# A change to a kernel

A Trainium2 kernel in raw Bass. Each change is traced through the code before it is run; then its result is given, and at the end why.

## The inputs

From the reference program:

~~~python
D_MODEL = 1024
BATCH = 1
SEQ = 256
DEPTH = 2
GRID_W = 64
CTX_LEN = 256
N_BRANCH = 4
BR_W = 512
A_HEADS = 4
A_DQK = 64
A_DV = 2 * A_DQK
A_QBLOCK = 128
ROPE_BASE = 10000.0
HY_W = BR_W
HY_ORDER = 2
HY_SHORT = 3
HY_BANDS = 16
HY_EMB = 1 + 2 * HY_BANDS
HY_HID = 64
HY_MIN_DECAY = math.log(1e-2) / 1.5
HY_MAX_DECAY = math.log(1e-2) / 0.3
FN_W = BR_W
FN_GROUPS = 4
DN_HEADS = 4
DN_DK = 128
DN_DV = 128
DN_SHORT = 3
DN_CHUNK = 64
D_FF = 4 * D_MODEL
EPS = 1e-6
OFF_AQ = 0
OFF_AK = OFF_AQ + A_HEADS * 2 * A_DQK
OFF_AV = OFF_AK + A_HEADS * 2 * A_DQK
OFF_HY = OFF_AV + A_HEADS * A_DV
OFF_FN = OFF_HY + (HY_ORDER + 1) * HY_W
OFF_DN = OFF_FN + FN_W
OFF_DZ = OFF_DN + DN_HEADS * (2 * DN_DK + DN_DV)
OFF_DA = OFF_DZ + DN_HEADS * DN_DV
OFF_DB = OFF_DA + 2 * DN_HEADS
N_IN = OFF_DB + 2 * DN_HEADS
kernel_name = 'hybrid_diffattn_hyena_fnet_gdn_dit'
F32 = jnp.float32
~~~

The reference program's inputs, by name, type and shape:

~~~text
x: float32 [1, 256, 1024]
c: float32 [1, 1024]
ctx: float32 [1, 256, 1024]
c_ctx: float32 [1024]
w_ada: float32 [2, 1024, 6144]
b_ada: float32 [2, 6144]
norm1: float32 [2, 1024]
norm2: float32 [2, 1024]
w_in: float32 [2, 1024, 5648]
attn_qk_gain: float32 [2, 2, 64]
attn_lambda: float32 [2, 4, 64]
attn_subln: float32 [2, 128]
hy_conv: float32 [2, 3, 1536]
hy_w1: float32 [2, 33, 64]
hy_b1: float32 [2, 64]
hy_freq: float32 [2, 2, 64]
hy_w2: float32 [2, 64, 64]
hy_b2: float32 [2, 64]
hy_w3: float32 [2, 64, 2048]
hy_bias: float32 [2, 2, 512]
dn_conv: float32 [2, 3, 1536]
dn_a_log: float32 [2, 2, 4]
dn_dt_bias: float32 [2, 2, 4]
dn_norm: float32 [2, 128]
w_gate: float32 [2, 4, 1024, 1024]
w_branch: float32 [2, 4, 512, 1024]
w_o: float32 [2, 1024, 1024]
w_mlp1: float32 [2, 1024, 4096]
w_mlp2: float32 [2, 4096, 1024]
~~~

## The kernel

This version passes the check below. Parts that the changes do not touch are left out, as marked.

~~~python
import math
from contextlib import ExitStack
import numpy as np
import concourse.bass as bass
from concourse import mybir
F32 = mybir.dt.float32
F32R = mybir.dt.float32r
ALU = mybir.AluOpType
ACT = mybir.ActivationFunctionType
AX = mybir.AxisListType.X
P = 128
D = 1024
KD = D // P
L = 256
T = 2 * L
# ... lines 16 to 25 left out
STRIP = 256
KS = 4
RAW = 4
# ... lines 29 to 34 left out
def constant_table():
# ... lines 36 to 85 left out
    tt = np.linspace(0.0, 1.0, L, dtype=np.float32)[:, None].astype(np.float64)
# ... lines 87 to 92 left out
    back = dec.copy()
# ... lines 94 to 96 left out
def build(nc, x, c, ctx, c_ctx, w_ada, b_ada, norm1, norm2, w_in, attn_qk_gain, attn_lambda, attn_subln,
# ... lines 98 to 100 left out
    with es:
        def sb(name, shape):
            return es.enter_context(nc.sbuf_tensor(name, shape, F32))
        def sem(name):
            return es.enter_context(nc.semaphore(name))
        tab = sb("tab", [P, table.shape[1]])
        xT = sb("xT", [P, KD, T])
        raw = sb("raw", [P, RAW, KS, STRIP])
# ... lines 109 to 115 stand in the diff
        wab = sb("wab", [P, KD, 16])
        vecs = sb("vecs", [P, 2 * 64 + P + P + 256 + 8 + 8])
        qkgain = vecs[:, 0:128]
        subln = vecs[:, 128:256]
        dnnorm = vecs[:, 256:384]
        lamv = vecs[:, 384:640]
        alog = vecs[:, 640:648]
        dtb = vecs[:, 648:656]
        small = sb("small", [P, 704])
        csil = sb("csil", [P, KD, 2])
        def sbr(name, shape):
            return es.enter_context(nc.sbuf_tensor(name, shape, F32R))
# ... lines 128 to 133 stand in the diff
        bigr = sbr("bigr", [P, BIG])
        y = big[:, 0:N_BRANCH * HEADS * T].rearrange("p (n h t) -> p n h t", n=N_BRANCH, h=HEADS)
        ARENA0 = N_BRANCH * HEADS * T
        ARENA = BIG - ARENA0
        arena = big[:, ARENA0:BIG]
        arena_r = bigr[:, ARENA0:BIG]
        def carve(*shapes, at=0, arena=arena):
# ... lines 141 to 179 left out
        HYB = dict(zip(("z0", "z1", "K", "cb", "inv", "zt", "bias", "u"),
# ... lines 181 to 189 left out
        y_hl, acc_hl = carve((2, HEADS, T), (2, KD, T), at=6144, arena=arena_r)
        a_hl = carve((2, DFF // P // 2, T), arena=arena_r)
        outs = carve((2, D))
        gv = small[:, 0:32].rearrange("p (t e) -> p t e", t=NT)
        def sm(a, n=32):
            return small[:, a:a + n]
        G_, BETA, GC, EGC, ETOT, EDL, BEG, SC = 0, 32, 64, 160, 192, 224, 256, 288
        O_STAT, QK_STAT, LAM, MAXC, SUMC, HYC = 416, 448, 560, 580, 600, 620
        MT = [[0, 1, 2, 3], [1, 0, 3, 2]]
        COPIES = ["dIT", "A2", "B2", "A4", "A8", "V0", "Y0", "V1", "Y1", "V2", "Y2", "vn"]
        NC_ = len(COPIES)
# ... lines 201 to 226 left out
        vecs_loaded = sem("vecs_loaded")
        hyw_loaded = sem("hyw_loaded")
        fnw_loaded = sem("fnw_loaded")
        strip_loaded = [sem(f"strip_loaded{i}") for i in range(RAW)]
        unit_done = sem("unit_done")
        unit_free = [sem(f"unit_free{b}") for b in range(UNITS)]
        filled = sem("filled")
        work_free = [sem(f"work_free{b}") for b in range(WORK)]
        act_step, dve_step, pool_step = sem("act_step"), sem("dve_step"), sem("pool_step")
        act_left, dve_left, pool_left = sem("act_left"), sem("dve_left"), sem("pool_left")
        names = ("cols_ready cT_ready mod_ready sq_ready sum_taken rstd_ready h_ready x_ready x_added gate_cols "
                 "g_ready decays_ready block_conv block_silu block_sq block_rstd block_normed block_tok "
# ... lines 239 to 245 stand in the diff
        SD = {n: [sem(f"{n}{d}") for d in range(2)] for n in dnames}
        counts = {}
        def link(eng, ins, s):
            k = (str(eng.engine), s.name)
            counts[k] = counts.get(k, 0) + 1
            ins.then_inc(s, 1)
            eng.wait_ge(s, counts[k])
        def signals(eng, ins, s):
            k = (str(eng.engine), s.name)
            counts[k] = counts.get(k, 0) + 1
            ins.then_inc(s, 1)
# ... lines 257 to 268 left out
        def by_columns(w, off, n):
            return [w[512 * kh:512 * (kh + 1), off + STRIP * s:off + STRIP * (s + 1)]
                    .rearrange("(k p) n -> p k n", p=P) for s in range(n // STRIP) for kh in range(2)]
        PAIRS = [(0, 1), (1,)]
        MODGROUPS = 6 * D // STRIP
        def add_mods(li):
            for g in range(MODGROUPS):
                add(("mod", g), li, by_columns(w_ada[li], STRIP * g, STRIP), [1, 1], 1)
        add_mods(0)
        for li in range(DEPTH):
# ... lines 279 to 306 left out
        def _(pe):
# ... lines 308 to 317 left out
            def strip():
                n = n_strip[0]
                n_strip[0] += 1
                pe.wait_ge(S["lo_ready"], n + 1)
# ... lines 322 to 328 left out
            def mm(o_, a, b, start=True, stop=True):
                return nc.tensor.matmul(o_, a, b, start=start, stop=stop)
            def mm3(o_, a, b, first, last, shared=False):
                for i, (p_, q_) in enumerate(((0, 0), (1, 0), (0, 1))):
                    m = nc.tensor.matmul(o_, a(p_), b(q_), start=first and i == 0, stop=last and i == 2,
                                         skip_group_check=shared)
                return m
# ... lines 336 to 371 left out
            def mod_group(li, g):
                assert first_strip[("mod", g), li] == n_strip[0]
# ... lines 374 to 376 left out
                for kh in range(2):
                    w = strip()
                    for k in range(KS):
                        m = mm3(bank[0:2, 0:STRIP], lambda p_: chl[:, p_, KS * kh + k, :], lambda q_: w[:, q_, k, :],
                                kh + k == 0, kh == 1 and k == KS - 1)
                    m.then_inc(unit_done, 1)
            def mod_turn(li, g):
                pe.wait_ge(S["modrow_ready"], li * MODGROUPS + g + 1)
                b = fill(("mod", li, g))
                for i in range(2):
                    m = nc.tensor.transpose(b[:, 2 * i:2 * i + 2], modrow[0:2, i * P:(i + 1) * P], ident[0:2, 0:2])
# ... lines 388 to 392 left out
            def start_():
                for li in range(DEPTH):
# ... lines 395 to 398 left out
                    nc.tensor.transpose(b[:, 0:100], rows[0:100, 0, :], ident[0:100, 0:100])
                    n = 52 if li == 0 else 36
                    nc.tensor.transpose(b[:, 128:128 + n], rows[0:n, 1, :], ident[0:n, 0:n]).then_inc(filled, 1)
                pe.wait_ge(x_loaded, 32)
                for k in range(KD):
                    b = fill(("x", k))
                    turn(b, [stage[:, m, k * P:(k + 1) * P] for m in range(NT)]).then_inc(filled, 1)
                pe.wait_ge(S["clo_ready"], 1)
# ... lines 407 to 409 left out
            def norm(li, which):
                tk = toks(li) if which else slice(0, T)
                n = 2 * li + which
                b = fill(("ms", li, which))
                for k in range(KD):
                    pe.wait_ge(S["sq_ready"], KD * n + k + 1)
                    m = mm(b[:, tk], ones, tmp[:, k % 2, tk], k == 0, k == KD - 1)
                    if k < KD - 1:
                        m.then_inc(S["sum_taken"], 1)
                m.then_inc(filled, 1)
            def dn(li):
# ... lines 421 to 431 stand in the diff
                b = fill(("gcum", li))
                bt = b[:, 0:32].rearrange("p (t e) -> p t e", t=NT)
                for d in range(2):
                    mm(bt[:, :, 4 * d:4 * d + 4], const(f"tri{d}"), gv[:, :, 4 * d:4 * d + 4])
                m = mm(b[:, 32:64], ones, small[:, 0:32])
                m.then_inc(filled, 1)
                for blk in range(8):
                    pe.wait_ge(S["block_sq"], li * 8 + blk + 1)
                    b = fill(("ss", li, blk))
                    mm(b, ones, tmp[:, blk % 2, :]).then_inc(filled, 1)
# ... lines 442 to 449 left out
                for step in range(4):
                    q = li * 4 + step
                    sc = [(d, DS[d], MT[d][step]) for d in range(2)]
                    def heads(b, a, r, lvl=None):
                        for h in range(HEADS):
                            m = mm(b[:, h * P:(h + 1) * P], a(h), r(h))
                        m.then_inc(filled, 1)
                    for d, s, m_ in sc:
                        pe.wait_ge(SD["trig_ready"][d], q + 1)
                        b = fill(("gcb", q, d))
                        mm(b, ones, s["P5"]).then_inc(filled, 1)
# ... lines 461 to 465 left out
                    for d, s, m_ in sc:
                        pe.wait_ge(SD["dI_ready"][d], q + 1)
                        turn(fill(("dIT", q, d)), [hs(s["dI"])(h) for h in range(4)]).then_inc(filled, 1)
                    for d, s, m_ in sc:
                        for hp in range(2):
                            b = fill((f"kq{hp}", q, d))
                            for i in range(2):
                                h = 2 * hp + i
                                m = mm(b[:, i * STRIP:(i + 1) * STRIP], qkvT[:, 4 + h, m_ * P:(m_ + 1) * P],
                                       qkvT[:, h:h + 5:4, m_ * P:(m_ + 1) * P])
                            m.then_inc(filled, 1)
                    for d, s, m_ in sc:
                        pe.wait_ge(SD["A_ready"][d], q + 1)
                        turn(fill(("B", q, d)), [hs(s["A"])(h) for h in range(4)]).then_inc(filled, 1)
                    def prod(nm, a, r, waits):
                        for d, s, m_ in sc:
                            for wn, wk in waits:
                                pe.wait_ge(SD[wn][d], wk)
                            b = fill((nm, q, d))
                            heads(b, hs(s[a]), hs(s[r]))
                    cp = lambda nm: ("copied", q * NC_ + COPIES.index(nm) + 1)
# ... lines 487 to 490 left out
                    for d, s, m_ in sc:
                        pe.wait_ge(SD["blk_ready"][d], 3 * q + 3)
# ... lines 493 to 505 left out
                    for lv in range(3):
                        for d, s, m_ in sc:
                            pe.wait_ge(SD["U_ready"][d], 6 * q + 3 + lv)
                            turn(fill((f"V{lv}", q, d)), [hs(s[cur])(h) for h in range(4)]).then_inc(filled, 1)
# ... lines 510 to 514 left out
                    for d, s, m_ in sc:
                        if step == 0:
                            pe.wait_ge(S["seg_ready"], 2 * (li + 1))
                        else:
                            pe.wait_ge(SD["S_ready"][d], q - li)
# ... lines 520 to 536 left out
            def att(li):
# ... lines 538 to 551 left out
                for i, m_ in enumerate(tiles(li)):
# ... lines 553 to 558 left out
                    for h in range(HEADS):
                        if i == 0 and h == 0:
                            pe.wait_ge(S["qkT_ready"], 8 * (li + 1))
                        for cc in range(2):
                            b = fill(("s", li, m_, h, cc))
                            sl = slice(64 * cc, 64 * cc + 64)
                            mm(b[:, 0:nk * P], A["qT"][sl, h, m_ * P:(m_ + 1) * P],
                               A["kT"][sl, h, 0:nk * P]).then_inc(filled, 1)
# ... lines 567 to 580 left out
            def hyena(li):
# ... lines 582 to 584 left out
                mm(b[0:HY_HID, 0:L], H_["w1"][0:HY_EMB, :], H_["feats"][0:HY_EMB, :]).then_inc(filled, 1)
                pe.wait_ge(S["hyf_sin"], 2 * li + 1)
                b = fill(("f2", li))
                mm(b[0:HY_HID, 0:L], H_["w2"][0:HY_HID, :], H_["s"][0:HY_HID, :]).then_inc(filled, 1)
# ... lines 589 to 665 left out
            def merge(li):
# ... lines 667 to 671 left out
                with pe.Fori(0, N_BRANCH) as n:
                    for i in range(12):
                        jj, j = i // 6, i % 6
                        w = whl[:, i % RING]
                        pe.wait_ge(S["lo_ready"], s0 + i + 1 + n * 12)
# ... lines 677 to 684 left out
                        else:
                            if i == 4:
                                pe.wait_ge(S["ysplit"], N_BRANCH * li + 1 + n)
# ... lines 688 to 692 left out
            def tail(li):
                tk = toks(li)
                pe.wait_ge(S["acc_split"], li + 1)
                feature_strips("wo", li, lambda q_, k: acc_hl[:, q_, k, tk], tk)
                norm(li, 1)
                pe.wait_ge(S["h_ready"], 2 * li + 2)
                for hf in range(2):
# ... lines 700 to 703 left out
                    with pe.Fori(0, 4) as i:
                        for e in range(2):
                            for cb in range(2):
                                pe.wait_ge(unit_free[2 * e + cb], u0 // UNITS + i)
                            for kh in range(2):
                                pe.wait_ge(S["lo_ready"], s0 + 2 * e + kh + 1 + i * 4)
                                for cb in range(2):
                                    m = block_products(unit_bank[2 * e + cb], whl[:, kh], cb, h_part(tk), KS * kh,
# ... lines 712 to 719 left out
                    with pe.Fori(0, 2) as i:
                        for e in range(2):
                            for cb in range(2):
                                pe.wait_ge(unit_free[2 * e + cb], u0 // UNITS + i)
                            for kc in range(4):
                                pe.wait_ge(S["lo_ready"], s0 + 4 * e + kc + 1 + i * 8)
                                for cb in range(2):
                                    block_products(unit_bank[2 * e + cb], whl[:, kc % RING], cb,
                                                   lambda q_, k: a_hl[:, q_, k, tk], KS * kc, kc, 4, tk)\
                                        .then_inc(unit_done, 1)
            def leave():
                for i in range(4):
                    b = fill(("out", i))
                    pe.wait_ge(S["x_added"], 24 * DEPTH)
                    m_, half = 2 + i // 2, i % 2
                    turn(b, [xT[:, 4 * half + k, m_ * P:(m_ + 1) * P] for k in range(4)]).then_inc(filled, 1)
# ... lines 736 to 745 left out
        def filled_bank(eng, key):
            n = fill_at[key]
            eng.wait_ge(filled, n + 1)
            return work_bank[n % WORK]
        def give_fill(eng, key):
            eng.sem_inc(work_free[fill_at[key] % WORK], 1)
        def unit_mark(key, li, i):
            per = {"dz": len(PAIRS[li]), "aq": len(PAIRS[li])}.get(key, 2)
            return first_mark[key, li] + (1 + per) * (i // per) + 2 + i % per
        def unit_bank_of(eng, key, li, i):
            eng.wait_ge(unit_done, unit_mark(key, li, i))
            return unit_bank[(first_unit[key, li] + i) % UNITS]
        def split_hi(act, n, i=0, step=0, done=None):
            r = n % RING
# ... lines 760 to 771 stand in the diff
        def lo_ahead(eng, n):
            if n + RING < len(strips):
                split_lo(eng, n + RING)
        def take_over(eng, key, li):
            eng.wait_ge(S["lo_ready"], first_strip[key, li] + RING)
        def give_unit(eng, key, li, i):
            eng.sem_inc(unit_free[(first_unit[key, li] + i) % UNITS], 1)
        left = {"act": act_left, "dve": dve_left, "pool": pool_left}
        def enter(eng, n):
            if n:
                for s_ in left.values():
                    eng.wait_ge(s_, n)
# ... lines 784 to 793 left out
        def _(sp):
            def load_rows(li):
                if li:
                    sp.wait_ge(filled, fill_at["cols", 0] + 1)
                for dst, src in ((rows[0:48, 0, :], b_ada[li]), (rows[48:56, 0, :], norm1[li]),
                                 (rows[56:64, 0, :], norm2[li]),
                                 (rows[64:100, 0, :], hy_conv[li].rearrange("a c -> (a c)")),
                                 (rows[0:36, 1, :], dn_conv[li].rearrange("a c -> (a c)"))):
                    sp.dma_start(dst, src.rearrange("(r c) -> r c", c=P)).then_inc(rows_loaded, 16)
                if li == 0:
                    sp.dma_start(rows[36:44, 1, :], c_ctx.rearrange("(r c) -> r c", c=P)).then_inc(rows_loaded, 16)
                    sp.dma_start(rows[44:52, 1, :], c.rearrange("a (r c) -> (a r) c", c=P)).then_inc(rows_loaded, 16)
            def load_strip(n):
                if n >= RAW:
                    sp.wait_ge(S["lo_ready"], n - RAW + 1)
                sp.dma_start(raw[:, n % RAW], strips[n]).then_inc(strip_loaded[n % RAW], 16)
            def load_in_loop(n, i, step, src):
                sp.wait_ge(S["lo_ready"], n - RAW + 1 + i * step)
                sp.dma_start(raw[:, n % RAW], src).then_inc(strip_loaded[n % RAW], 16)
            def load_vecs(li):
                enter(sp, ph(li, 0))
                for dst, src in ((qkgain, attn_qk_gain[li].rearrange("a b -> (a b)")), (subln, attn_subln[li]),
# ... lines 816 to 818 left out
                    sp.dma_start(dst, src.unsqueeze(0).to_broadcast([P, src.shape[0]])).then_inc(vecs_loaded, 16)
                sp.dma_start(wab[:], w_in[li, :, OFF_DA:OFF_DA + 16].rearrange("(k p) n -> p k n", p=P))\
                  .then_inc(vecs_loaded, 16)
# ... lines 822 to 831 left out
            for li in range(DEPTH):
# ... lines 833 to 849 left out
                for hf in range(2):
# ... lines 851 to 858 left out
                    with sp.Fori(0, 4) as i:
                        for kc in range(4):
                            r0 = hf * DFF // 2 + 512 * kc
                            src = w_mlp2[li, r0:r0 + 512, bass.ds(i * STRIP, STRIP)]
# ... lines 863 to 867 left out
        def _(act):
            def step(ins, s_=act_step):
                link(act, ins, s_)
            def f(o_, i_, fn, **kw):
                return nc.scalar.activation(o_, i_, fn, **kw)
            def copy(o_, i_):
                return nc.scalar.copy(o_, i_)
            def rsqrt(o_, i_, n, s_, done=None, after=None):
                step(f(o_, i_, ACT.Ln, bias=eps[0:o_.shape[0]], scale=1.0 / n))
                if after:
                    after()
                step(f(o_, o_, ACT.Exp, scale=-0.5), s_)
            def start_():
# ... lines 881 to 883 left out
                for s_ in range(2):
                    step(f(csil[:, :, s_], cols[:, 0, 1, 36 + 8 * s_:44 + 8 * s_], ACT.Silu))
                    step(copy(chl[:, 0, :, s_], csil[:, :, s_]), S["cT_ready"])
                for k in range(KD):
                    b = filled_bank(act, ("x", k))
                    step(copy(xT[:, k, :], b), S["x_ready"])
# ... lines 890 to 892 left out
            def mod_row(li, g):
                n = first_strip[("mod", g), li]
# ... lines 895 to 897 left out
                if g:
                    act.wait_ge(filled, fill_at["mod", li, g - 1] + 1)
                u = first_unit[("mod", g), li]
                step(copy(modrow[0:2, :], unit_bank[u % UNITS][0:2, 0:STRIP]), S["modrow_ready"])
                act.sem_inc(unit_free[u % UNITS], 1)
            def norm(li, which):
                tk = toks(li) if which else slice(0, T)
                n = 2 * li + which
                if li or which:
                    act.wait_ge(S["x_added"], 24 * li + 8 * which)
# ... lines 908 to 914 stand in the diff
                    act.wait_ge(S["hn_ready"], KD * n + k + 1)
                    for s_ in (range(2) if which == 0 else streams(li)):
# ... lines 917 to 923 stand in the diff
                step(f(sm(SC + 32), sm(SC + 32), ACT.Ln, bias=one))
                step(f(sm(SC + 96), sm(SC + 96), ACT.Exp, scale=-1.0))
                step(f(sm(HYC, 8), alog, ACT.Exp), S["decays_ready"])
                def silu(blk):
                    act.wait_ge(S["block_conv"], cv(li, "dn", blk))
                    step(f(qkvT[:, blk, :], qkvT[:, blk, :], ACT.Silu), S["block_silu"])
                n0 = first_strip["dn", li]
# ... lines 931 to 938 left out
                def square(blk):
                    step(f(tmp[:, blk % 2, :], qkvT[:, blk, :], ACT.Square), S["block_sq"])
                square(0)
                square(1)
                for blk in range(8):
                    b = filled_bank(act, ("ss", li, blk))
                    rsqrt(tmp[:, blk % 2, :], b, 1, S["block_rstd"], after=lambda: give_fill(act, ("ss", li, blk)))
# ... lines 946 to 948 left out
                for blk in range(4, 12):
                    b = filled_bank(act, ("tok", li, blk))
                    dst = k_tok if blk < 8 else v_tok
                    step(copy(dst[:, :, (blk % 4) * P:(blk % 4 + 1) * P], hd(b)), S["block_tok"])
                    give_fill(act, ("tok", li, blk))
                act.wait_ge(S["gate_cols"], 2 * li + 2)
                step(f(sm(EGC, 96), sm(GC, 96), ACT.Exp), S["decays_ready"])
                for st in range(4):
                    q = 4 * li + st
                    def cp(nm, dst):
                        for d in range(2):
                            b = filled_bank(act, (nm, q, d))
                            step(copy(DS[d][dst], b), SD["copied"][d])
                            give_fill(act, (nm, q, d))
                    for d in range(2):
                        act.wait_ge(SD["far_ready"][d], q + 1)
# ... lines 965 to 972 stand in the diff
                    weave(6 * st)
                    cp("dIT", "ITt")
                    cp("A2", "P1")
                    cp("B2", "P2")
                    weave(6 * st + 1)
                    cp("A4", "P3")
                    weave(6 * st + 2)
                    cp("A8", "P5")
                    weave(6 * st + 3)
                    for lv in range(3):
                        cp(f"V{lv}", "P2")
                        cp(f"Y{lv}", "P4")
                        if lv < 2:
                            weave(6 * st + 4 + lv)
                    cp("vn", "P3")
                for d in range(2):
                    act.wait_ge(SD["o_added"][d], o_visits(li))
# ... lines 990 to 992 left out
                step(copy(small[:, 700:701], one), act_left)
            def token_units(key, li, dst, fn):
                n, u = first_strip[key, li], 0
                prs = PAIRS[li] if key in ("dz", "aq") else (0, 1)
                for s_ in range(2):
                    hi_ahead(act, n + 2 * s_)
                    hi_ahead(act, n + 2 * s_ + 1)
                    for pr in prs:
                        b = unit_bank_of(act, key, li, u)
                        step(f(dst[:, 2 * pr:2 * pr + 2, s_ * STRIP:(s_ + 1) * STRIP],
# ... lines 1003 to 1008 left out
            def turned(li, nm, br):
                for m_ in tiles(li):
                    b = filled_bank(act, (nm, li, m_))
                    step(copy(y[:, br, :, m_ * P:(m_ + 1) * P], hd(b)), S["y_turned"])
                    give_fill(act, (nm, li, m_))
            def att(li):
# ... lines 1015 to 1018 left out
                step(f(sm(LAM, 2), sm(LAM, 2), ACT.Exp))
# ... lines 1020 to 1026 left out
                for i, m_ in enumerate(tiles(li)):
# ... lines 1028 to 1032 left out
                    for h in range(HEADS):
                        n = att_n(li, i, h)
                        for cc in range(2):
# ... lines 1036 to 1038 left out
                            step(f(a_P[:, h % 2, cc, 0:nk * P], b[:, 0:nk * P], ACT.Exp, scale=0.125,
                                   bias=small[:, MAXC + 8 + par:MAXC + 9 + par],
# ... lines 1041 to 1051 left out
            def hyena(li):
# ... lines 1053 to 1066 left out
                act.wait_ge(S["hyf_done"], li + 1)
# ... lines 1068 to 1107 left out
            def merge(li):
# ... lines 1109 to 1112 left out
                with act.Fori(0, N_BRANCH) as n:
                    act.wait_ge(unit_done, m0 + n * 20)
                    copy(y_hl[:, 0], y[:, bass.ds(n, 1)].rearrange("p a h t -> p (a h) t"))\
                        .then_inc(S["yhi_ready"], 1)
# ... lines 1117 to 1127 left out
            def mlp(li):
                tk = toks(li)
                for hf in range(2):
                    s0, u0, m0 = strip_loop(("mlp1", hf), li)
                    r0 = 16 * (2 * li + hf)
                    with act.Fori(0, 4) as i:
                        for e in range(2):
                            for kh in range(2):
                                split_hi(act, s0 + 2 * e + kh + RING, i, 4, m0 + 3 * e + (1, 3)[kh] + i * 6)
                            for cb in range(2):
                                g = 2 * e + cb
                                act.wait_ge(S["mlp_ready"], r0 + g + 1 + i * 4)
                                f(tmp[:, cb, tk], unit_bank[g][:, tk], ACT.Relu).then_inc(S["relu_ready"], 1)
# ... lines 1141 to 1170 left out
        def _(dve):
            V = nc.vector
            def step(ins, s_=dve_step):
                link(dve, ins, s_)
            def tt(o_, a, b, op, s_=dve_step):
                step(V.tensor_tensor(o_, a, b, op), s_)
            def ts(o_, a, s1, s2, op0, op1=None, s_=dve_step):
                if op1 is None:
                    step(V.tensor_scalar(o_, a, s1, None, op0), s_)
                else:
                    step(V.tensor_scalar(o_, a, s1, s2, op0, op1), s_)
            def stt(o_, a, sc, b, op0, op1, s_=dve_step):
                step(V.scalar_tensor_tensor(o_, a, sc, b, op0, op1), s_)
            def cp(o_, a, s_=dve_step):
                step(V.tensor_copy(o_, a), s_)
            ADD, MUL, SUB, MAX = ALU.add, ALU.mult, ALU.subtract, ALU.max
            def start_():
                split_lo(dve, 0)
                split_lo(dve, 1)
                for li in range(DEPTH):
                    b = filled_bank(dve, ("cols", li))
                    n = 52 if li == 0 else 36
                    cp(cols[:, li, 0, 0:100], b[:, 0:100])
                    cp(cols[:, li, 1, 0:n], b[:, 128:128 + n], S["cols_ready"])
                    give_fill(dve, ("cols", li))
                    if li == 0:
                        dve.wait_ge(S["cT_ready"], 2)
                        tt(chl[:, 1], csil[:], chl[:, 0].bitcast(F32), SUB)
                        cp(small[:, 0:1], one, S["clo_ready"])
                        step(V.memset(tmp[:, 0, 0:1], 0.0), S["mlp_ready"])
                        step(V.memset(tmp[:, 1, 0:1], 0.0), S["mlp_ready"])
                for g in range(MODGROUPS):
                    lo_ahead(dve, first_strip[("mod", g), 0])
                    lo_ahead(dve, first_strip[("mod", g), 0] + 1)
# ... lines 1205 to 1208 left out
            def mod_cols(li, g):
                b = filled_bank(dve, ("mod", li, g))
                tt(mod[:, li, 2 * g:2 * g + 2, :], b[:, 0:4].rearrange("p (f s) -> p f s", s=2),
                   cols[:, li, 0, 2 * g:2 * g + 2].unsqueeze(2).to_broadcast([P, 2, 2]), ADD)
                give_fill(dve, ("mod", li, g))
            def amps(li):
                for w in range(2):
                    stt(amp[:, li, w], mod[:, li, 24 * w + 8:24 * w + 16, :], 1.0,
                        cols[:, li, 0, 48 + 8 * w:56 + 8 * w].unsqueeze(2).to_broadcast([P, KD, 2]), ADD, MUL,
# ... lines 1218 to 1237 stand in the diff
            def conv(key, li, blk, dst, base, tk):
                b = unit_bank_of(dve, key, li, blk)
                w = [cols[:, li, 0 if key == "hy" else 1, base + 12 * i + blk:base + 12 * i + blk + 1] for i in range(3)]
                p3 = b[:, tk].rearrange("p (s t) -> p s t", t=L)
                d3 = dst[:, tk].rearrange("p (s t) -> p s t", t=L)
                ts(d3, p3, w[1], None, MUL)
                stt(d3[:, :, 1:L], p3[:, :, 0:L - 1], w[0], d3[:, :, 1:L], MUL, ADD)
                stt(d3[:, :, 0:L - 1], p3[:, :, 1:L], w[2], d3[:, :, 0:L - 1], MUL, ADD, S["block_conv"])
# ... lines 1246 to 1248 left out
            def dn(li):
                dve.wait_ge(vecs_loaded, 7 * 16 * (li + 1))
                b = filled_bank(dve, ("dab", li))[:, 0:64].rearrange("p (t e) -> p t e", t=NT)
                tt(t8(sm(SC)), b[:, :, 0:8], dtb.unsqueeze(1).to_broadcast([P, NT, 8]), ADD)
                cp(t8(sm(SC + 96)), b[:, :, 8:16])
                give_fill(dve, ("dab", li))
                ts(sm(SC + 64), sm(SC), 0.0, None, MAX)
                stt(sm(SC + 32), sm(SC), -1.0, sm(SC), MUL, ALU.min, S["gate_cols"])
                for blk in range(12):
                    conv("dn", li, blk, qkvT[:, blk], 0, slice(0, T))
                    if blk == 1:
                        dve.wait_ge(S["decays_ready"], 2 * li + 1)
                        tt(sm(SC), sm(SC + 64), sm(SC + 32), ADD)
                        stt(t8(sm(G_)), t8(sm(SC)), -1.0, small[:, HYC:HYC + 8].unsqueeze(1)
                            .to_broadcast([P, NT, 8]), MUL, MUL)
                        ts(sm(SC + 96), sm(SC + 96), 1.0, None, ADD)
                        step(V.reciprocal(sm(BETA), sm(SC + 96)), S["g_ready"])
                b = filled_bank(dve, ("gcum", li))
                cp(sm(GC, 64), b[:, 0:64])
                give_fill(dve, ("gcum", li))
                tt(sm(GC + 64), sm(GC + 32), sm(GC), SUB, S["gate_cols"])
                for blk in range(8):
                    dve.wait_ge(S["block_rstd"], 8 * li + blk + 1)
                    v = qkvT[:, blk, :]
                    stt(v, v, P ** -0.5 if blk < 4 else 1.0, tmp[:, blk % 2, :], MUL, MUL, S["block_normed"])
                dve.wait_ge(S["decays_ready"], 2 * li + 2)
                tt(sm(BEG), sm(EGC), sm(BETA), MUL)
                for st in range(4):
                    q = 4 * li + st
                    sc = [(d, DS[d], MT[d][st], filled_bank) for d in range(2)]
                    def col4(a, m_, d):
                        return bc_heads(small[:, a + 8 * m_ + 4 * d:a + 8 * m_ + 4 * d + 4])
                    for d in range(2):
                        s_, m_ = DS[d], MT[d][st]
                        b = filled_bank(dve, ("gcb", q, d))
                        tt(hd(s_["dI"]), hd(b), over_heads(const(f"far{d}")), ADD, SD["far_ready"][d])
# ... lines 1285 to 1289 left out
                    for d in range(2):
                        s_, m_ = DS[d], MT[d][st]
                        dve.wait_ge(SD["dI_ready"][d], q + 1)
                        for h in range(HEADS):
                            hs = slice(h * P, (h + 1) * P)
                            col = BETA + 8 * m_ + 4 * d + h
# ... lines 1296 to 1298 left out
                    for d in range(2):
                        s_ = DS[d]
                        dve.wait_ge(SD["copied"][d], NC_ * q + 1)
# ... lines 1302 to 1333 left out
                    for d in range(2):
# ... lines 1335 to 1338 left out
                        dve.wait_ge(SD["vb_ready"][d], q + 1)
# ... lines 1340 to 1379 left out
            def att(li):
# ... lines 1381 to 1419 left out
                for i, m_ in enumerate(tiles(li)):
                    nk = 2 if m_ < 2 else 4
                    def combine(h):
# ... lines 1423 to 1429 left out
                        ks = slice(0, nk * P)
# ... lines 1431 to 1446 left out
            def hyena(li):
# ... lines 1448 to 1492 left out
                for n in range(2):
                    K = H_["K"][:, n]
                    for s_ in streams(li):
# ... lines 1496 to 1507 left out
                        for t_ in range(2):
                            u = H_["u"][:, 2 * s_ + t_]
                            tt(H_["zt"], u[:, 2, :], H_["bias"][:, n, :], MUL)
                            b = filled_bank(dve, ("zt", zz, t_))
                            tt(H_["zt"], H_["zt"], b, ADD)
                            give_fill(dve, ("zt", zz, t_))
                            tt(u[:, 2, :], H_["zt"], u[:, n, :], MUL, S["z_ready"] if t_ else dve_step)
                cp(small[:, 701:702], one, dve_left)
            def merge(li):
                tk = toks(li)
                s0, u0, m0 = strip_loop("merge", li)
                cp(small[:, 701:702], one, dve_left)
                enter(dve, ph(li, 4))
                step(V.memset(m_acc, 0.0), S["acc_added"])
                take_over(dve, "merge", li)
                with dve.Fori(0, N_BRANCH) as n:
                    dve.wait_ge(S["yhi_ready"], N_BRANCH * li + 1 + n)
                    V.tensor_tensor(y_hl[:, 1], y[:, bass.ds(n, 1)].rearrange("p a h t -> p (a h) t"),
                                    y_hl[:, 0].bitcast(F32), SUB).then_inc(S["ysplit"], 1)
                    for jj in range(2):
                        for j in range(4):
                            split_lo(dve, s0 + 6 * jj + j + RING, n, 12)
                        for g in range(4):
# ... lines 1531 to 1535 left out
                            V.tensor_tensor(tmp[:, g % 2, tk], unit_bank[g][:, tk], m_sg[:, g, tk], MUL)\
# ... lines 1537 to 1539 left out
                            V.tensor_tensor(m_acc[:, i, tk], m_acc[:, i, tk], tmp[:, g % 2, tk], ADD)\
                             .then_inc(S["acc_added"], 1)
                            dve.wait_ge(S["acc_added"], 33 * li + 1 + n * 8 + i + 1)
                for k in range(KD):
                    cp(acc_hl[:, 0, k, tk], m_acc[:, k, tk])
                    tt(acc_hl[:, 1, k, tk], m_acc[:, k, tk], acc_hl[:, 0, k, tk].bitcast(F32), SUB,
                       S["acc_split"] if k == KD - 1 else dve_step)
            def residual(key, li, gate):
                n0, per = first_strip[key, li], (2 if key == "wo" else 4)
                for blk in range(KD):
                    if blk % 2 == 0:
                        for i in range(per):
                            lo_ahead(dve, n0 + per * (blk // 2) + i)
                    if key == "wo":
                        b = unit_bank_of(dve, key, li, blk)
                    else:
                        dve.wait_ge(unit_done, first_mark[key, li] + 8 * (blk // 2) + 7 + blk % 2)
# ... lines 1557 to 1564 stand in the diff
                for hf in range(2):
                    s0, u0, m0 = strip_loop(("mlp1", hf), li)
                    r0 = 16 * (2 * li + hf)
                    if hf:
                        dve.wait_ge(unit_done, strip_end[first_strip[("mlp2", 0), li] + 15])
                    with dve.Fori(0, 4) as i:
                        for e in range(2):
                            for kh in range(2):
                                split_lo(dve, s0 + 2 * e + kh + RING, i, 4)
                            for cb in range(2):
                                g = 2 * e + cb
                                t_ = tmp[:, cb, tk]
# ... lines 1577 to 1579 left out
                                V.tensor_tensor(t_, t_, t_, MUL).then_inc(S["sq2_ready"], 1)
                                dve.wait_ge(S["sq2_ready"], 2 * (r0 + g) + 1 + i * 8)
                                V.tensor_copy(hi, t_).then_inc(S["sq2_ready"], 1)
                                dve.wait_ge(S["sq2_ready"], 2 * (r0 + g) + 2 + i * 8)
                                V.tensor_tensor(lo, t_, hi.bitcast(F32), SUB).then_inc(S["mlp_ready"], 1)
                    residual(("mlp2", hf), li, 40)
                cp(small[:, 701:702], one, dve_left)
# ... lines 1587 to 1597 left out
        def _(pool):
            G = nc.gpsimd
            def step(ins, s_=pool_step):
                link(pool, ins, s_)
# ... lines 1602 to 1606 left out
            def dn(li):
# ... lines 1608 to 1616 left out
                for st in range(4):
# ... lines 1618 to 1620 left out
                    for d in range(2):
                        m_ = MT[d][st]
                        if st:
                            pool.wait_ge(SD["S_ready"][d], q - li)
# ... lines 1625 to 1631 left out
                    for lv, cp_ in ((0, 3), (1, 7), (2, 9)):
                        for d in range(2):
                            m_, s_ = MT[d][st], DS[d]
                            pool.wait_ge(SD["copied"][d], NC_ * q + cp_)
                            pool.wait_ge(SD["A_ready"][d], q + 1)
                            step(G.tensor_tensor(hd(s_["dI"]), hd(s_["A"]), over_heads(const(f"off{32 << lv}")),
                                                 ALU.mult), SD["aoff_ready"][d])
                            if lv == 0:
                                step(G.tensor_tensor(hd(s_["IT"]), hd(k_tok[:, m_, :]), col4(EDL, m_, d), ALU.mult),
                                     SD["kdec_ready"][d])
                                pool.wait_ge(SD["U_ready"][d], 6 * q + 1)
# ... lines 1643 to 1681 left out
~~~

## The check

Each version is built for the chip and then run in the instruction-level simulator with its race detector on. The run must end, and the outputs must be finite and agree with the reference within bounds. A version can fail by a data race, a semaphore race, a deadlock, NaN or inf, wrong values, a read of memory that it has not written, or a refusal by the build. The simulator fills memory that was never written with NaN and refuses most reads of bytes that still belong to an earlier tile.

## Change 1, to the kernel above

~~~diff
--- before.py
+++ after.py
@@ -109,7 +109,7 @@
         rows = sb("rows", [P, 2, P])
         cols = sb("cols", [P, DEPTH, 2, P])
         mod = sb("mod", [P, DEPTH, MODS, 2])
-        modrow = sb("modrow", [P, STRIP])
+        modrow = rows[:].rearrange("p a c -> p (a c)")
         amp = sb("amp", [P, DEPTH, 2, KD, 2])
         rstd = sb("rstd", [P, T])
         tmp = sb("tmp", [P, 2, T])
@@ -128,6 +128,7 @@
         whl = sbr("whl", [P, RING, 2, KS, STRIP])
         hhl = sbr("hhl", [P, 2, KD, T])
         chl = sbr("chl", [P, 2, KD, 2])
+        wab_hl = sbr("wab_hl", [P, 2, KD, 16])
         BIG = 26624
         with nc.sbuf_tensor("big", [P, BIG], F32) as big:
             pass
@@ -239,7 +240,7 @@
                  "token_copied seg_ready o_normed y_turned stat_ready stat_root qk_ready qkT_ready max_ready "
                  "exp_ready a_ready aT_ready o_copied hyf_arg hyf_sin hyf_taps z_ready zf_ready hy_u fn_u fn_v "
                  "sg_ready mul_done acc_added relu_ready mlp_ready out_ready out_stored hi_ready lo_ready modrow_ready "
-                 "clo_ready hn_ready hhi_ready hyf_done yhi_ready ysplit acc_split sq2_ready").split()
+                 "clo_ready hn_ready hhi_ready hyf_done yhi_ready ysplit acc_split sq2_ready wab_split").split()
         S = {n: sem(n) for n in names}
         dnames = ("trig_ready far_ready dI_ready A_ready IT_ready blk_ready U_ready aoff_ready copied vb_ready "
                   "kdec_ready r_ready S_ready o_added").split()
@@ -421,11 +422,11 @@
                 pe.wait_ge(S["h_ready"], 2 * li + 1)
                 pe.wait_ge(vecs_loaded, 7 * 16 * (li + 1))
                 b = fill(("dab", li))
+                pe.wait_ge(S["wab_split"], li + 1)
                 for m_ in range(NT):
-                    for p_ in range(2):
-                        for k in range(KD):
-                            m = mm(b[:, 16 * m_:16 * m_ + 16], hhl[:, p_, k, m_ * P:(m_ + 1) * P].bitcast(F32),
-                                   wab[:, k, :], p_ + k == 0, p_ == 1 and k == KD - 1)
+                    for k in range(KD):
+                        m = mm3(b[:, 16 * m_:16 * m_ + 16], lambda p_: hhl[:, p_, k, m_ * P:(m_ + 1) * P],
+                                lambda q_: wab_hl[:, q_, k, :], k == 0, k == KD - 1)
                 m.then_inc(filled, 1)
                 feature_strips("dn", li, h_part(slice(0, T)), slice(0, T))
                 pe.wait_ge(S["g_ready"], li + 1)
@@ -760,12 +761,18 @@
             act.wait_ge(strip_loaded[n % RAW], 16 * (n // RAW + 1) + i * (16 * step // RAW))
             if done is not None:
                 act.wait_ge(unit_done, done)
-            nc.scalar.copy(whl[:, r, 0], raw[:, n % RAW]).then_inc(S["hi_ready"], 1)
+            for h in range(2):
+                ks = slice(KS // 2 * h, KS // 2 * (h + 1))
+                nc.scalar.copy(whl[:, r, 0, ks], raw[:, n % RAW, ks]).then_inc(S["hi_ready"], 1)
         def split_lo(eng, n, i=0, step=0):
             r = n % RING
-            eng.wait_ge(S["hi_ready"], n + 1 + i * step)
-            eng.tensor_tensor(whl[:, r, 1], raw[:, n % RAW], whl[:, r, 0].bitcast(F32), ALU.subtract)\
-               .then_inc(S["lo_ready"], 1)
+            for h in range(2):
+                ks = slice(KS // 2 * h, KS // 2 * (h + 1))
+                eng.wait_ge(S["hi_ready"], 2 * n + h + 1 + i * (2 * step))
+                ins = eng.tensor_tensor(whl[:, r, 1, ks], raw[:, n % RAW, ks], whl[:, r, 0, ks].bitcast(F32),
+                                        ALU.subtract)
+                if h:
+                    ins.then_inc(S["lo_ready"], 1)
         def hi_ahead(act, n):
             if n + RING < len(strips):
                 split_hi(act, n + RING, done=strip_end[n])
@@ -908,7 +915,7 @@
                 for k in range(KD):
                     if k >= 2:
                         act.wait_ge(S["sum_taken"], (KD - 1) * n + k - 1)
-                    step(f(tmp[:, k % 2, tk], xT[:, k, tk], ACT.Square), S["sq_ready"])
+                    f(tmp[:, k % 2, tk], xT[:, k, tk], ACT.Square).then_inc(S["sq_ready"], 1)
                 b = filled_bank(act, ("ms", li, which))
                 rsqrt(rstd[:, tk], b[:, tk], D, S["rstd_ready"], after=lambda: give_fill(act, ("ms", li, which)))
                 for k in range(KD):
@@ -917,7 +924,7 @@
                         sl = slice(s_ * L, (s_ + 1) * L)
                         ins = f(hhl[:, 0, k, sl], tmp[:, k % 2, sl], ACT.Identity,
                                 bias=mod[:, li, 24 * which + k, s_:s_ + 1])
-                        step(ins, S["hhi_ready"] if s_ == 1 else act_step)
+                    ins.then_inc(S["hhi_ready"], 1)
             def dn(li):
                 act.wait_ge(S["gate_cols"], 2 * li + 1)
                 step(f(sm(SC + 32), sm(SC + 32), ACT.Exp))
@@ -965,8 +972,8 @@
                         for h in range(HEADS):
                             v = DS[d]["dI"][:, h * P:(h + 1) * P]
                             col = GC + 8 * MT[d][st] + 4 * d + h
-                            step(f(v, v, ACT.Exp, bias=small[:, col:col + 1], scale=-1.0),
-                                 SD["dI_ready"][d] if h == 3 else act_step)
+                            ins = f(v, v, ACT.Exp, bias=small[:, col:col + 1], scale=-1.0)
+                        step(ins, SD["dI_ready"][d])
                     def weave(i):
                         if li == 0:
                             mod_row(1, i)
@@ -1218,20 +1225,26 @@
                         S["mod_ready"])
             def norm(li, which):
                 nn = 2 * li + which
+                if which == 0:
+                    dve.wait_ge(vecs_loaded, 7 * 16 * (li + 1))
+                    cp(wab_hl[:, 0], wab[:])
+                    tt(wab_hl[:, 1], wab[:], wab_hl[:, 0].bitcast(F32), SUB, S["wab_split"])
                 dve.wait_ge(S["rstd_ready"], nn + 1)
                 ss = range(2) if which == 0 else streams(li)
                 def low(k):
                     dve.wait_ge(S["hhi_ready"], KD * nn + k + 1)
                     for s_ in ss:
                         sl = slice(s_ * L, (s_ + 1) * L)
-                        stt(hhl[:, 1, k, sl], tmp[:, k % 2, sl], mod[:, li, 24 * which + k, s_:s_ + 1],
-                            hhl[:, 0, k, sl].bitcast(F32), ADD, SUB,
-                            S["h_ready"] if k == KD - 1 and s_ == 1 else dve_step)
+                        ins = V.scalar_tensor_tensor(hhl[:, 1, k, sl], tmp[:, k % 2, sl],
+                                                     mod[:, li, 24 * which + k, s_:s_ + 1],
+                                                     hhl[:, 0, k, sl].bitcast(F32), ADD, SUB)
+                    step(ins, S["h_ready"] if k == KD - 1 else dve_step)
                 for k in range(KD):
                     for s_ in ss:
                         sl = slice(s_ * L, (s_ + 1) * L)
-                        stt(tmp[:, k % 2, sl], xT[:, k, sl], amp[:, li, which, k, s_:s_ + 1], rstd[:, sl], MUL, MUL,
-                            S["hn_ready"] if s_ == 1 else dve_step)
+                        ins = V.scalar_tensor_tensor(tmp[:, k % 2, sl], xT[:, k, sl],
+                                                     amp[:, li, which, k, s_:s_ + 1], rstd[:, sl], MUL, MUL)
+                    ins.then_inc(S["hn_ready"], 1)
                     if k:
                         low(k - 1)
                 low(KD - 1)
@@ -1557,8 +1570,9 @@
                         b = unit_bank[blk % UNITS]
                     for s_ in streams(li):
                         sl = slice(s_ * L, (s_ + 1) * L)
-                        stt(xT[:, blk, sl], b[:, sl], mod[:, li, gate + blk, s_:s_ + 1], xT[:, blk, sl], MUL, ADD,
-                            S["x_added"] if s_ == 1 else dve_step)
+                        ins = V.scalar_tensor_tensor(xT[:, blk, sl], b[:, sl], mod[:, li, gate + blk, s_:s_ + 1],
+                                                     xT[:, blk, sl], MUL, ADD)
+                    step(ins, S["x_added"])
                     dve.sem_inc(unit_free[(first_unit[key, li] + blk) % UNITS], 1)
             def mlp(li):
                 tk = toks(li)
~~~

### Trace

1. Hunks in order.
- H1: `modrow` becomes a [P,256] view of `rows` [P,2,P].
- H2: new `wab_hl` F32R [P,2,8,16], 1 KiB per partition. H1 frees 1 KiB.
- H3: new semaphore `wab_split`.
- H4: PE `dab` waits `wab_split`, uses `mm3` on `hhl` and `wab_hl`.
- H5: `split_hi` and `split_lo` work in two halves of KS; `hi_ready` counts 2 per strip.
- H6: ACT Square loses its self-wait on `sq_ready`.
- H7: ACT Identity into `hhl[:,0]`, one `hhi_ready` increment on the last `s_`, no self-wait.
- H8: ACT Exp on `dI`, link only after h=3.
- H9: DVE `norm` writes `wab_hl`; `low` links once per k; the `tmp` writes increment `hn_ready` without a self-wait.
- H10: DVE `residual` links once per block on `x_added`.

2. H1, write against the old readers. Does `copy(modrow[0:2, :], unit_bank...)` overwrite `rows` while it is still needed? `rows` is read by the PE transposes in `start_`, for li=0 and li=1, ahead of the `x` fills. ACT `start_` takes `filled_bank(act, ("x", k))` for k=0..7, whose fill numbers come after both `cols` fills. The increment of the `cols` fill sits on the second transpose, and the Trainium skill, "TensorE: Matmul & The Clock Gate", states that matmuls start and end in program order. The call site of `mod_row` at lines 890 to 892 is left out. Independently, `mod_row` needs the unit from `mod_group`, which PE issues after `pe.wait_ge(S["clo_ready"], 1)`, hence after the transposes.

3. H1, the DMAs. `load_rows(1)` writes `rows[0:48, 0, :]` and `rows[0:36, 1, :]`, covering partitions 0 and 1. The li=1 transposes read these, and the wait on `rows_loaded` belongs to lines 395 to 398, left out. Once the second `cols` fill is counted, no printed line writes or reads `rows` again. `mod_turn` reads `modrow[0:2, i*P:(i+1)*P]`, i=0,1, all 256 columns written by the copy, behind `modrow_ready`. The next copy waits `fill_at["mod", li, g - 1] + 1`. The view has the right shape and dtype.

4. H9, first block. `dve.wait_ge(vecs_loaded, 7 * 16 * (li + 1))` is 112 for li=0 and 224 for li=1, the full count of that layer's seven DMAs, matching the constant in `dn`. Can it deadlock? `load_vecs(li)` waits only in `enter(sp, ph(li, 0))` for the three `left` semaphores. For li=1, DVE gives `cp(small[:, 701:702], one, dve_left)` at the end of `mlp`, before the next `norm`. The order of SP's queue at lines 833 to 849 is left out; a `load_strip` ahead of `load_vecs` would wait on `lo_ready` from earlier DVE work, and `residual` runs `lo_ahead` before that point. No cycle shows in the printed lines.

5. H9 and H4, `wab_hl`. `cp` links on `dve_step`, so `tt` reads a finished high part; `tt` raises `wab_split` to li+1, which PE waits for. Both parts are written under the name `wab_hl` before the first read. The F32R write by `tensor_copy` and the `bitcast(F32)` read have the form of `acc_hl`. Overwrite for li=1: DVE `dn(0)` took `filled_bank(dve, ("dab", 0))`, so PE's reads ended earlier. DVE's read of `wab` ends before `dve_left`, which gates the next load.

6. H4, accumulation. For m_=0..3 the output is columns 16m_..16m_+16; k=0,i=0 carries `start`, k=7,i=2 carries `stop`, 24 matmuls per group. Groups close one after another, so a later `start` clears bits of finished sums only and leaves the data. Products are hi·hi, lo·hi, hi·lo; only lo·lo drops. Both operands are F32R tiles; the lambdas are called inside `mm3` while k holds.

7. H5, counts. Strip n gives two increments, so half h is ready at 2n+h+1: n=0 gives 1, 2; n=5 gives 11, 12. In the merge loop with step 12, trip i adds 24 per trip. All increments come from ACT's queue. `lo_ready` stays one per strip, on h=1. Does it cover the h=0 subtraction, which reads `raw` and writes `whl`? The Trainium skill, "PSUM — Partial Sum Buffer", gives the ScalarE, VectorE and GpSimdE queues as strict FIFO, and the two halves touch disjoint bytes, so no same-engine read follows a write here. Other waits on `hi_ready`, if any, are in lines left out.

8. H6. Square k writes `tmp[:, k % 2]`; k=0 and 1 use different slots; k=2 waits `sum_taken` 7n+1, k=7 waits 7n+6, each after PE read that slot, which followed `sq_ready`. `rsqrt` waits on the `ms` fill, after all eight. DVE's first `tmp` write follows `rstd_ready`. Closed by those waits.

9. H7. Slices s_=0,1 of `hhl[:, 0, k]` are disjoint; `hhi_ready` rises once per k, as before. ACT's later reuse of `tmp` comes through `h_ready` or `x_added` chains started after `low(7)`, which waits `hhi_ready` 8nn+8.

10. H9, the unlinked `tmp` writes. DVE order: write(0), write(1), low(0), write(2), low(1), ..., write(7), low(6), low(7). Does `low(k)` read `tmp[:, k % 2]` before write(k) lands? The Trainium skill, "VectorE: DVE Perf Modes", warns that a same-engine read after write needs a semaphore. `low(k)` begins with `dve.wait_ge(S["hhi_ready"], KD * nn + k + 1)`; ACT raised that after waiting `hn_ready` at KD·n+k+1, attached to write(k)'s last instruction. The chain is complete. Write(2) into slot 0 follows low(0), which ends in `step(ins, dve_step)`, and ACT's read of slot 0 ended before `hhi_ready` 1. For k=7, write(7) follows the linked low(5). `h_ready` rises once per norm.

11. H8 and H10. The four Exp instructions work in place on disjoint head columns, and the link on the last gives `dI_ready` q+1. In `residual` the `xT` slices are disjoint, `x_added` rises once per block, 24 per layer, and the link precedes `dve.sem_inc(unit_free...)`, so the bank is released after the read completes.

12. Weighing. No printed line leads to a certain fault. Semaphore counts agree with their waits and space is unchanged. The remaining exposure is a signal on the last of several same-engine instructions, the unprinted SP order and the F32R `dab` matmul. The riskiest new access is `low(k)` reading `tmp` written without a self-wait, closed by `dve.wait_ge(S["hhi_ready"], KD * nn + k + 1)`. The version should pass.

Verdict before the run: it passes the check (chance of passing: 77 in 100).

### Result

The version passed the check.

## Why change 1 passed

A near version failed with a data race:

~~~text
RaceCondition: Single-core race (core 0)
WRITE(tmp) without proper synchronization with prior op READ(tmp) which is DVE instruction #141, but this WRITE is only synchronized with DVE instructions through #138.
Prior Instruction I-16265 : DVE TensorScalarPtr wait:S[hhi_ready]>=1 out=[dt.float32r@hhl_set+4096:[[8192, 128], [1, 256]]] in=[dt.float32@tmp_set:[[1024, 128], [1, 256]], dt.float32@mod_set:[[192, 128], [1, 1]], dt.float32@hhl_set:[[8192, 128], [1, 256]]] op0=AluOpType.add reverse0=False op1=AluOpType.subtract reverse1=False apply_transpose=False is_tensor_scalar_addr=False is_scalar_tensor_tensor=True is_tensor_tensor_scan=False negate_second_output=False 
[cut]
~~~

From that version to this one:

~~~diff
--- before.py
+++ after.py
@@ -1239,6 +1239,5 @@
                                                      mod[:, li, 24 * which + k, s_:s_ + 1],
                                                      hhl[:, 0, k, sl].bitcast(F32), ADD, SUB)
-                    if k == KD - 1:
-                        step(ins, S["h_ready"])
+                    step(ins, S["h_ready"] if k == KD - 1 else dve_step)
                 for k in range(KD):
                     for s_ in ss:
~~~

The most exposed place is DVE `norm`, where the change removes the self-wait from the writes to `tmp[:, k % 2, sl]`. The two slots alternate, so the write for k=2 goes into the slot that `low(0)` has just read on the same engine. The line that keeps it right is `step(ins, S["h_ready"] if k == KD - 1 else dve_step)`. `step` calls `link`, which increments on the instruction's completion and makes DVE wait for it, after every `low(k)`.

The near version had `if k == KD - 1: step(ins, S["h_ready"])`, so `low(0)` to `low(6)` had no wait behind them. Its message names the prior read, I-16265 with `wait:S[hhi_ready]>=1`, output `hhl`, input `tmp`: the first instruction of `low(0)` in the first norm. The racing write is cut from the message, but the numbering places it. With `low(0)` starting at #141, the two writes for k=1 are #139 and #140, and #138 is the last write for k=0, which the `hn_ready` and `hhi_ready` chain covers. The next write to those bytes in DVE's order is the k=2 write into slot 0.

The deciding rule comes from the message: a write must be synchronised with an earlier read of the same bytes, and this one was covered through #138 while the read is #141. The page cited in step 10 measures stale data for a same-engine read after write; it does not say whether a write after read does harm on the chip (not run).

The trace in hindsight. Step 10 decided it: "Write(2) into slot 0 follows low(0), which ends in `step(ins, dve_step)`" names the line whose absence raced in the near version. Steps 2, 3 and 4 rested on left-out lines (the `mod_row` call site, the `rows_loaded` wait, SP's order), step 7 on unseen `hi_ready` waits, step 11 on 24 `x_added` per layer from a printed constant. The run settles, for the simulator, that SP's order forms no cycle with the new `vecs_loaded` wait, that a signal on the last of several same-engine instructions was accepted, and that the F32R `dab` products stay within bounds. It settles nothing about the chip.

To carry over. When a raw Bass change thins out same-engine self-waits around a two-slot buffer such as `tmp[:, k % 2]`, list that engine's reads and writes per slot in issue order. Check that each rewrite of a slot has a wait on the completion of the last read of it, besides the waits that cover read after write.
